# A change to a kernel

A Trainium2 kernel in raw Bass. Each change is traced through the code before it is run; then its result is given, and at the end why.

## The inputs

From the reference program:

~~~python
D_MODEL = 1024
BATCH = 1
SEQ = 1024
DEPTH = 2
CTX_LEN = 256
GRID_W = 64
N_MIXERS = 3
ROPE_BASE = 10000.0
EPS = 1e-6
BLOCK = 128
A_HEADS = 16
A_KV_HEADS = 4
A_GROUP = A_HEADS // A_KV_HEADS
A_HEAD_DIM = D_MODEL // A_HEADS
A_WIDTH = A_HEADS * A_HEAD_DIM
A_KV_WIDTH = A_KV_HEADS * A_HEAD_DIM
A_IN = 2 * A_WIDTH + 2 * A_KV_WIDTH
WINDOW = 128
B_HEADS = 16
B_NOPE = 64
B_ROPE = 32
B_V = 64
B_Q_LORA = D_MODEL // 2
B_KV_LORA = D_MODEL // 4
B_WIDTH = B_HEADS * B_V
B_IN = B_Q_LORA + B_KV_LORA + B_ROPE + B_WIDTH
C_INNER = 2 * D_MODEL
C_HEAD_DIM = 64
C_HEADS = C_INNER // C_HEAD_DIM
C_GROUPS = 4
C_HPG = C_HEADS // C_GROUPS
C_STATE = 128
C_CONV_K = 3
C_CHUNK = 128
C_CONV_DIM = C_INNER + 2 * C_GROUPS * C_STATE
C_IN = C_INNER + C_CONV_DIM + 2 * C_HEADS
DT_MIN = 1e-3
DT_MAX = 1e-1
F32 = jnp.float32
PLE_DIM = 256
RET_HEADS = 4
RET_HEAD_DIM = 128
SB_HEADS = 4
SB_HEAD_DIM = 128
RET_WIDTH = RET_HEADS * RET_HEAD_DIM
SB_WIDTH = SB_HEADS * SB_HEAD_DIM
def setup_inputs(seed=0):
    out = dict(first_inputs(seed))
    for name, value in second_inputs(seed + 1).items():
        if name != "x":
            out[name + "_2"] = value
    return out
def setup_inputs(seed=0):
    import zlib
    import numpy as np
    out = dict(_drawn_inputs(seed))
    spreads = {}
    factors = {'ctx': 3.677,
     'ada_b': 6.358,
     'norm_g': 8.0,
     'a_sink': 8.0,
     'b_q_norm': 8.0,
     'b_w_uq': 3.401,
     'b_kv_norm': 8.0,
     'rwkv_w1_2': 21.515,
     'rwkv_w2_2': 8.0,
     'rwkv_a0_2': 4.103,
     'rwkv_a1_2': 3.935,
     'rwkv_a2_2': 3.957,
     'rwkv_lnx_bias_2': 8.0}
    for name, (base, spread) in spreads.items():
        noise = np.random.default_rng([zlib.crc32(name.encode()), seed]).standard_normal(out[name].shape)
        drawn = base * np.exp(spread * noise) if base else spread * noise
        out[name] = __import__('jax').numpy.asarray(drawn.astype(out[name].dtype))
    for name, factor in factors.items():
        out[name] = (out[name] * factor).astype(out[name].dtype)
    return out
~~~

## The kernel

This version passes the check below. Parts that the changes do not touch are left out, as marked.

~~~python
import math
from contextlib import ExitStack, contextmanager
import numpy as np
import concourse.bass as bass
from concourse import mybir
from concourse.alu_op_type import AluOpType as ALU
F32 = mybir.dt.float32
ACT = mybir.ActivationFunctionType
AX = mybir.AxisListType
P = 128
D = 1024
KD = D // P
CTX_TILES, X_TILES = 2, 8
ALL_TILES = CTX_TILES + X_TILES
BANK = 512
# ... lines 16 to 47 left out
    half = R_DIM // 2
# ... lines 49 to 88 left out
class Steps:
# ... lines 90 to 101 left out
    def end(self):
# ... lines 103 to 108 left out
    def load(self, sp, names=None):
# ... lines 110 to 122 left out
class Ahead:
    def __init__(self, nc, mem, name, core, x, bank, gain, shift, rows, final=None):
# ... lines 125 to 127 left out
        self.stat = mem.enter_context(nc.sbuf_tensor(f"{name}_stat", [P, 2], F32))
# ... lines 129 to 163 left out
class Front:
    def __init__(self, nc, mem, name, core, gain, shift, psum, one_row=False, hT=None):
# ... lines 166 to 168 left out
        self.xn = mem.enter_context(nc.sbuf_tensor(f"{name}_xn", [P, D], F32))
        self.junk = self.xn if one_row else mem.enter_context(nc.sbuf_tensor(f"{name}_squares", [P, D], F32))
        self.hT = mem.enter_context(nc.sbuf_tensor(f"{name}_hT", [P, KD, P], F32)) if hT is None else hT
        self.stat = mem.enter_context(nc.sbuf_tensor(f"{name}_stat", [P, 2], F32))
        self.stat_steps = nc.alloc_semaphore(f"{name}_stat_steps")
        self.xn_made = nc.alloc_semaphore(f"{name}_xn_made")
        self.xT_made = nc.alloc_semaphore(f"{name}_xT_made")
        self.hT_made = nc.alloc_semaphore(f"{name}_hT_made")
# ... lines 177 to 212 left out
class Core:
    def __init__(self, nc, mem):
        self.x = mem.enter_context(nc.sbuf_tensor("x_rows", [P, ALL_TILES, D], F32))
        self.ident = mem.enter_context(nc.sbuf_tensor("ident", [P, P], F32))[:, :]
# ... lines 217 to 222 left out
        self.hT = mem.enter_context(nc.sbuf_tensor("columns", [P, KD, P], F32))[:, :, :]
# ... lines 224 to 237 left out
        last = pe.matmul(bank[thin_rows(k % THIN), 0:n], left[:, :, k], right[:, k, :], start=(k < THIN), stop=(k + THIN >= KD))
# ... lines 239 to 356 left out
class LaterModulation:
    WIDTH = 256
    PER = 256 // P
    CHUNKS = [(0, c) for c in range(8, 12)] + [(1, c) for c in range(12)]
# ... lines 361 to 363 left out
        self.core, self.a, self.rows_out = core, a, rows_out
# ... lines 365 to 369 left out
        self.stored = [sem(f"stored{k}") for k in range(2)]
# ... lines 371 to 442 left out
    uu, tt = halves(u), halves(tmp)
# ... lines 444 to 449 left out
def window_qkv(nc, core, a, qT, kT, v, w_q, q_in, x_in, hT, hT_dram, mask, mask_in, sink_rows, sink_in):
    name = "wq"
    NT, H, KV = ALL_TILES, A_HEADS, A_KV * A_DIM
    with ExitStack() as mem:
# ... lines 454 to 467 left out
        with nc.Block() as block:
# ... lines 469 to 511 left out
            def _(dve):
# ... lines 513 to 518 left out
                def columns(i):
                    dve.wait_ge(xT_made, i)
                    if i >= 2:
                        dve.wait_ge(kv_made, i - 1)
                        dve.wait_ge(hT_stored[i % 2], (i // 2) * 16)
                    h = hT[i % 2]
                    tt(h, xT_banks.rearrange("p (k t) -> p k t", k=KD), fan(core.gain[:, 0, cond(i), :], P), ALU.mult).then_inc(hT_steps, 1)
                    dve.wait_ge(hT_steps, (i - 1) * 2 + 1)
                    tt(h, h, fan(core.shift[:, 0, cond(i), :], P), ALU.add).then_inc(hT_steps, 1)
                split = lambda t, heads: t.rearrange("p h (a s f) -> p h a s f", a=2, s=2)
# ... lines 529 to 787 left out
def gate_and_project(nc, core, name, o, o_from, tiles, weights, late, columns, gate_rows, next_tile, next_gain, next_shift, following, later=None, final=None):
    with ExitStack() as mem:
# ... lines 790 to 795 left out
        gate_in, g_made, silu_made, og_made, ogT_made, ogT_read, y_made, y_steps = (
            nc.alloc_semaphore(f"{name}_{n}") for n in (
# ... lines 798 to 812 left out
        Y_STEPS = 2
        CHUNKS = 0 if later is None else len(later.CHUNKS)
# ... lines 815 to 1058 left out
def latent_gate_and_project(nc, core, o, w_gate, w_gate_in, t1, first_in, w_later, hT, hT_dram, w_out, gate_row, final, following):
    name = "lg"
    PAIRS = X_TILES // 2
    J = 2 * PAIRS
    with ExitStack() as mem:
# ... lines 1064 to 1070 left out
        (b22_in, pair1_in, pair2_in, pair3_in, gate_in, wo_in, scaled, t1_made, t2_made, t3_made, t4_made, silu12_made, silu22_made, silu21_made,
         og11_made, og12_made, og22_made, og21_made, ogT_made, ogT_read, x11_made, x12_made, x22_made, x21_made) = (
            nc.alloc_semaphore(f"{name}_{n}") for n in (
# ... lines 1074 to 1298 left out
def latent_projections(nc, core, a, q_dram, qr_dram, k_dram, kr_dram, v_dram, hT, hT_dram, w_cq, w_cq_in, pair0, pair0_in):
# ... lines 1300 to 1329 left out
    with ExitStack() as mem:
# ... lines 1331 to 1351 left out
        with nc.Block() as block:
            @block.sync
            def _(sp):
# ... lines 1355 to 1378 left out
                X = slice(CTX_TILES * P, ALL_TILES * P)
# ... lines 1380 to 1507 left out
            def _(dve):
# ... lines 1509 to 1514 left out
                def columns(i):
                    cond = 1 if is_ctx(i) else 0
                    dve.wait_ge(xT_made, i)
                    if i >= 2:
                        dve.wait_ge(c_made, i - 1)
                        dve.wait_ge(hT_stored[i % 2], (i // 2) * 16)
                    h = hT[i % 2]
                    tt(h, xT_banks.rearrange("p (k t) -> p k t", k=KD), fan(core.gain[:, 1, cond, :], P), ALU.mult).then_inc(hT_steps, 1)
                    dve.wait_ge(hT_steps, (i - 1) * 2 + 1)
                    tt(h, h, fan(core.shift[:, 1, cond, :], P), ALU.add).then_inc(hT_steps, 1)
# ... lines 1525 to 1670 left out
def latent_attention(nc, core, q_dram, qr_dram, k_dram, kr_dram, v_dram, o, pair0, prefetch):
# ... lines 1672 to 1677 left out
    CHUNKS = [slice(c, min(c + BANK, K)) for c in range(0, K, BANK)]
# ... lines 1679 to 1681 left out
    with ExitStack() as mem:
# ... lines 1683 to 1691 left out
        kr_in, s_made, top_made, neg_made, p_made, pT_made, o_made, oT_moved, back_made, inverse_made, back_read = (
            nc.alloc_semaphore(f"{name}_{n}") for n in (
# ... lines 1694 to 2072 left out
def stick_projections(nc, core, a, weights, hT_dram, o, qT, kT, v):
    name = "sp"
    H, W = R_HEADS, R_HEADS * R_DIM
    LAST, CHUNK = X_TILES - 1, X_TILES // 2
    order = [LAST] + list(range(LAST))
    with ExitStack() as mem:
        hT = mem.enter_context(nc.sbuf_tensor(f"{name}_hT", [P, KD, CHUNK * P], F32))
        w_v, w_g, w_q, w_k = (weights.at[f"w{n}"] for n in range(4))
        hT_in = [nc.alloc_semaphore(f"{name}_hT_in{t}") for t in range(CHUNK)]
        zv_made, zg_made, v_moved, g_moved, turned_made, turned_moved = (
            nc.alloc_semaphore(f"{name}_{n}") for n in ("zv_made", "zg_made", "v_moved", "g_moved", "turned_made", "turned_moved"))
        v_banks, g_banks, turned_banks = [core.banks(n) for n in range(2)], [core.banks(2 + n) for n in range(2)], [core.banks(4 + n) for n in range(4)]
        turns = [(c, h, which) for c in range(2) for h in range(H) for which in range(2)]
        columns = lambda t: slice(t % CHUNK * P, (t % CHUNK + 1) * P)
# ... lines 2087 to 2148 left out
def stick_breaking(nc, core, a, o, qT, kT, v, room, prefetch):
    name = "sk"
    H, N = R_HEADS, X_TILES * P
    SCALE = R_DIM ** -0.5
    CHUNK, ROWS = BANK // P, 3
# ... lines 2154 to 2157 left out
    with ExitStack() as mem:
# ... lines 2159 to 2162 left out
        (mask_in, z_made, soft_steps, relu_made, summed, arg_made, w_made, turned, moved, pv_done, o_read) = (
            nc.alloc_semaphore(f"{name}_{n}") for n in (
# ... lines 2165 to 2277 left out
def project_and_gate(nc, core, a, name, layer, o_row, weights, other, places, t4, p_rows, pT_all, rows=None, heads_in=None, last=None, final=None, following=None):
    PD = 2
    PB = 2 * BANK // (PD * P)
    PAIRS = X_TILES // 2
    J = 2 * PAIRS
    with ExitStack() as mem:
# ... lines 2284 to 2291 left out
        (p_in, o_first_in, o_rest_in, turned, turned_read, t1_made, t2_made, t3_made, t4_made, p_turned, p_moved, pp_made, pp_read,
         sig_made, out_made, x11_made, x12_made, x22_made, x21_made) = (
            nc.alloc_semaphore(f"{name}_{n}") for n in (
# ... lines 2295 to 2306 left out
        if final is not None:
            gain, stat = final[2], sb("stat", [P, 2])
            squares = final[3]
            gain_in, stat_steps, normed, stored = (nc.alloc_semaphore(f"{name}_{n}") for n in ("gain_in", "stat_steps", "normed", "stored"))
        with nc.Block() as block:
# ... lines 2312 to 2434 left out
            def _(dve):
                def t_1(j):
                    b11, _, _, b12 = weights_of(j)
                    dve.tensor_tensor(b12, b12, b11, ALU.subtract).then_inc(t1_made, 1)
                def t_2(j):
                    _, _, b22, t1 = weights_of(j)
# ... lines 2441 to 2527 left out
            def _(pe):
                def turn(j, n):
# ... lines 2530 to 2540 left out
                    src = x(i) if q >= 0 else o_row(i)
                    for k in range(KD):
                        end = pe.transpose(turn_banks(j, n)[:, k * P:(k + 1) * P], src[:, k * P:(k + 1) * P], core.ident)
                    end.then_inc(turned, 1)
                def turn_p(n):
# ... lines 2546 to 2551 left out
                    for t in range(PB):
                        for k in range(PD):
                            at = (t * PD + k) * P
                            end = pe.transpose(p_banks[:, at:at + P], p_rows[:, n * PB + t, k * P:(k + 1) * P], core.ident)
                    end.then_inc(p_turned, 1)
                def gate(m):
# ... lines 2558 to 2564 left out
                    for k in range(PD):
                        end = pe.matmul(pp_bank(m), pT_all[:, i, k * P:(k + 1) * P], wp[:, k, half * BANK:(half + 1) * BANK], start=k == 0, stop=k == PD - 1)
# ... lines 2567 to 2578 left out
                for j in range(J):
                    _, _, b22, t1 = weights_of(j)
# ... lines 2581 to 2583 left out
                    seven.pe_5(pe, j, t1)
# ... lines 2585 to 2607 left out
                        gate(4 * q + 3)
                    if j + 1 < J:
                        seven.pe_2(pe, j + 1, pair_set(j + 1)[0], weights_of(j + 1)[1])
                    if 0 <= q + 1 < PAIRS:
# ... lines 2612 to 2618 stand in the diff
    KEY_STEPS = 6
    def __init__(self, nc, mem, core, a, raw, room):
        sb = lambda n, shape: mem.enter_context(nc.sbuf_tensor(f"rs_{n}", shape, F32))
        quarter = lambda n: [room[f"w{n}"][:, 2 * r:2 * r + 2, :].rearrange("p k n -> p (k n)") for r in range(4)]
        self.core, self.a, self.raw = core, a, raw
        self.r, self.kk, self.sw, self.e1 = quarter(2)
        self.e2, self.e00, self.k0, self.b0 = quarter(3)
        self.v0, self.t1, self.k_k, self.k_a = quarter(0)
# ... lines 2627 to 2629 left out
        self.norm, self.bonus = sb("norm", [P, W_HEADS]), sb("bonus", [P, 2, W_HEADS])
        self.q = {n: nc.alloc_semaphore(f"rs_{n}") for n in self.SIGNALS}
        self.kb_in, self.v_in = ([nc.alloc_semaphore(f"rs_{n}{s}") for s in range(2)] for n in ("kb_in", "v_in"))
    def split(self, t):
        return t.rearrange("p (h d) -> p h d", h=W_HEADS)
    def borrow(self, rows):
        self.first_t1, self.first_k_k, self.first_k_a, self.first_r_k = rows
        self.sum_banks = [self.core.banks(4 + c) for c in range(2)]
    def sp_constants(self, sp):
        sp.dma_start(self.decay_upto[:, :], self.a["decay_upto"]).then_inc(self.q["upto_in"], 16)
    def sp_rows(self, sp):
        first = slice(0, P)
        sp.dma_start(self.k0, self.raw[1][first, :]).then_inc(self.kb_in[0], 16)
        sp.dma_start(self.b0, self.raw[5][first, :]).then_inc(self.kb_in[0], 16)
        sp.dma_start(self.sw, self.raw[4][first, :]).then_inc(self.q["sw_in"], 16)
        sp.dma_start(self.r, self.raw[0][first, :]).then_inc(self.q["r_in"], 16)
    def sp_gains(self, sp, places):
        a = self.a
        for dst, src in zip(places, (a["rwkv_k_k_2"][0], a["rwkv_k_a_2"][0], a["rwkv_r_k_2"][0].rearrange("h d -> (h d)"))):
# ... lines 2649 to 2660 left out
        act.activation(self.first_t1, self.b0, ACT.Identity, bias=self.minus_one[:, :]).then_inc(q["less_one"], 1)
# ... lines 2662 to 2665 left out
        act.activation(self.e2, self.core.banks(4, 2), ACT.Exp, scale=-1.0).then_inc(q["L_moved"], 1)
# ... lines 2667 to 2669 left out
    def act_norms(self, act):
        q = self.q
        act.wait_ge(q["ss_steps"], 2)
        act.activation(self.norm[:, :], self.norm[:, :], ACT.Ln).then_inc(q["ln_made"], 1)
        act.wait_ge(q["ln_made"], 1)
        act.activation(self.norm[:, :], self.norm[:, :], ACT.Exp, scale=-0.5).then_inc(q["rnorm_made"], 1)
        act.wait_ge(q["sw_in"], 16)
        act.activation(self.e00, self.sw, ACT.Exp, scale=math.exp(-0.5)).then_inc(q["own_decay"], 1)
    def dve_keys(self, dve):
        q, tt, k, kk, t1 = self.q, dve.tensor_tensor, self.k0, self.kk, self.first_t1
        dve.wait_ge(q["keys_in"], 3 * 16)
        dve.wait_ge(self.kb_in[0], 32)
        tt(kk, k, self.first_k_k, ALU.mult).then_inc(q["kk_made"], 1)
        dve.wait_ge(q["less_one"], 1)
        tt(t1, t1, self.first_k_a, ALU.mult).then_inc(q["key_steps"], 1)
        dve.wait_ge(q["key_steps"], 1)
        tt(t1, t1, k, ALU.mult).then_inc(q["key_steps"], 1)
        dve.wait_ge(q["kk_made"], 1)
        dve.wait_ge(q["key_steps"], 2)
        tt(k, k, t1, ALU.add).then_inc(q["key_steps"], 1)
    def dve_sums(self, dve):
        q = self.q
        dve.wait_ge(q["kk_squared"], 1)
        dve.tensor_reduce(self.norm[:, :], self.split(self.e00), AX.X, ALU.add).then_inc(q["ss_steps"], 1)
        dve.wait_ge(q["ss_steps"], 1)
        dve.tensor_scalar(self.norm[:, :], self.norm[:, :], 1e-24, None, ALU.max).then_inc(q["ss_steps"], 1)
    def dve_scaled(self, dve):
        q, tt, b, kk = self.q, dve.tensor_tensor, self.b0, self.kk
        dve.wait_ge(q["rnorm_made"], 1)
# ... lines 2699 to 2724 stand in the diff
    R, K, V, G, W, A = range(6)
    STREAMS = (K, R, V, G)
    J = len(STREAMS) * PAIRS
    LOW_TILES = {0: (0, 1, 2), 1: (3, 4, 5), 2: (6, 7)}
    with ExitStack() as mem:
        sb = lambda n, shape: mem.enter_context(nc.sbuf_tensor(f"{name}_{n}", shape, F32))
        hT, mixed, squares = sb("hT", [P, KD, 1 + NT * P]), sb("mixed", [P, 2, KD, 2 * P]), sb("squares", [P, D])
        t2, t3, t4 = (sb(f"t{n}", [P, HK, BANK])[:, :, :] for n in (2, 3, 4))
        norm_columns, mu, stat = sb("norm_columns", [P, KD]), sb("mu", [P, 6, KD]), sb("stat", [P, 2])
# ... lines 2734 to 2742 left out
        s11, s12, s22, s21 = (quads[:, n, :] for n in range(4))
        flat = hT[:, :, :].rearrange("p k t -> p (k t)")
        scan.borrow([flat[:, n * D:(n + 1) * D] for n in range(4)])
# ... lines 2746 to 2756 stand in the diff
        letter = {K: "k", R: "r", V: "v", G: "g"}
        stream = lambda j: STREAMS[j // PAIRS]
        halves_of = lambda j: [weights.at[f"{letter[stream(j)]}{n}"] for n in range(2)]
        arrived_of = lambda j: [weights.arrived[f"{letter[stream(j)]}{n}"] for n in range(2)]
# ... lines 2761 to 2767 left out
        with nc.Block() as block:
            @block.sync
            def _(sp):
                sp.dma_start(norm_columns[:, :], columns_of(a["norm_gain_2"][1]), allow_slow_non_contiguous=True).then_inc(small_in, 16)
                for n in range(6):
                    sp.dma_start(mu[:, n, :], columns_of(a["odd_mu_2"][0, n]), allow_slow_non_contiguous=True).then_inc(mu_in, 16)
                for m, (down, up, bias) in enumerate((("rwkv_w1_2", "rwkv_w2_2", "rwkv_w0_2"), ("rwkv_a1_2", "rwkv_a2_2", "rwkv_a0_2"))):
                    sp.dma_start(w_down[:, m, :, :], weight_blocks(a[down][0])).then_inc(lora_in, 16)
                    sp.dma_start(w_up[0:LO, m, :], a[up][0]).then_inc(lora_in, 16)
                    sp.dma_start(w_up[LO:LO + 1, m, :], a[bias][0].unsqueeze(0)).then_inc(lora_in, 16)
                scan.sp_constants(sp)
                def store(j, made, count, src, n, half, stored):
                    i = 2 * (j % PAIRS) + n
                    sp.wait_ge(made, count)
                    sp.dma_start(raw[stream(j)][i * P:(i + 1) * P, half * BANK:(half + 1) * BANK], src).then_inc(stored, 16)
                def store_low(i, m):
                    sp.wait_ge(low_moved, 2 * i + m + 1)
                    sp.dma_start(raw[(W, A)[m]][i * P:(i + 1) * P, :], low_rows[:, m, :]).then_inc(low_stored[m], 16)
                for j in range(J):
                    gated = stream(j) == G
                    q = j % PAIRS + 1
                    lows = [(i, m) for i in LOW_TILES.get(j, ()) for m in range(2)]
                    store(j, seven.c11_read, j + 1, s11, 0, 0, stored11)
                    for i, m in lows[0:2]:
                        store_low(i, m)
                    store(j, *((silu12_made, q) if gated else (seven.c12_read, j + 1)), s12, 0, 1, stored12)
                    for i, m in lows[2:3]:
                        store_low(i, m)
                    if j % PAIRS == PAIRS - 1 and j + PAIRS + 1 < J:
                        sp.wait_ge(seven.made7, j + 1)
                        weights.load(sp, [f"{letter[stream(j + PAIRS + 1)]}{n}" for n in range(2)])
                    if j == J - PAIRS - 1:
                        sp.wait_ge(seven.made7, j + 1)
                        sp.wait_ge(stored11, (PAIRS + 1) * 16)
                        sp.wait_ge(stored12, (PAIRS + 1) * 16)
                        scan.sp_rows(sp)
                    store(j, *((silu22_made, q) if gated else (seven.c22_read, j + 1)), s22, 1, 1, stored22)
                    for i, m in lows[3:5]:
                        store_low(i, m)
                    store(j, *((silu21_made, q) if gated else (seven.c21_read, j + 1)), s21, 1, 0, stored21)
# ... lines 2808 to 2811 left out
                            sp.wait_ge(low_stored[m], NT * 16)
                        weights.load(sp, ("r0", "r1"))
                    if j == J - 3:
# ... lines 2815 to 2821 stand in the diff
                for arrived in arrived_of(0):
                    pool.wait_ge(arrived, 16)
                pool.tensor_tensor(t1, t1, b11, ALU.subtract).then_inc(t1_made, 1)
                pool.wait_ge(t1_made, 1)
                pool.tensor_tensor(t2, b22, t1, ALU.subtract).then_inc(t2_made, 1)
                for j in range(J):
                    pa, pb = pair_set(j)
                    pool.wait_ge(mix_made, j + 1)
                    seven.pool_s1(pool, j, pb)
# ... lines 2831 to 2836 stand in the diff
                    act.activation(squares[:, :], x(i), ACT.Square, accum_out=stat[:, 0:1]).then_inc(stat_steps, 1)
                    act.wait_ge(stat_steps, i * 3 + 1)
                    if i:
                        act.wait_ge(xn_made, i)
# ... lines 2841 to 2854 left out
                def c11(j):
                    act.wait_ge(seven.made2, j + 1)
                    if j:
                        act.wait_ge(stored11, j * 16)
                    act.activation(s11, seven.x[j % 2], ACT.Silu if stream(j) == G else ACT.Copy).then_inc(seven.c11_read, 1)
# ... lines 2860 to 2867 left out
                for j in range(J):
# ... lines 2869 to 2895 left out
                    if j == J - 2:
                        scan.act_less_one(act)
                        scan.act_decays(act)
# ... lines 2899 to 2905 left out
            def _(dve):
# ... lines 2907 to 2912 left out
                def columns(i):
                    dve.wait_ge(xT_made, FRONT_PARTS(i + 1))
                    tt(h_at(i), first_banks(i).rearrange("p (k t) -> p k t", k=KD), fan(norm_columns[:, :], P), ALU.mult).then_inc(hT_made, 1)
                def half_columns(i, half):
                    ks = slice(half * HK, (half + 1) * HK)
                    dve.wait_ge(xT_made, FRONT_PARTS(i) + half + 1)
                    tt(h_at(i)[:, ks, :], front_bank.rearrange("p (k t) -> p k t", k=HK), fan(norm_columns[:, ks], P), ALU.mult).then_inc(hT_made, 1)
                def mix(j):
                    i = 2 * (j % PAIRS)
                    out = mixed[:, j % 2, :, :]
                    dve.wait_ge(hT_made, FRONT_PARTS(i + 2))
# ... lines 2924 to 2933 stand in the diff
                        dve.wait_ge(low_made, 2 * i)
                    tt(diff, h_at(i, 1, 1), h_at(i), ALU.subtract).then_inc(diff_made, 1)
                    dve.wait_ge(diff_made, i + 1)
                    for m, n in enumerate((W, A)):
                        if i:
                            dve.wait_ge(down_made, 2 * i)
                        tt(low_of(m), diff, fan(mu[:, n, :], P), ALU.mult).then_inc(low_steps, 1)
                        dve.wait_ge(low_steps, 2 * i + m + 1)
                        tt(low_of(m), low_of(m), h_at(i), ALU.add).then_inc(low_made, 1)
                def t_1(j):
                    for arrived in arrived_of(j):
                        dve.wait_ge(arrived, 16)
                    b11, _, _, b12 = weights_of(j)
                    tt(b12, b12, b11, ALU.subtract).then_inc(t1_made, 1)
                def t_2(j):
                    _, _, b22, t1 = weights_of(j)
                    dve.wait_ge(t1_made, j // PAIRS + 1)
                    dve.wait_ge(seven.made6, j)
                    tt(t2, b22, t1, ALU.subtract).then_inc(t2_made, 1)
                def t_3(j):
# ... lines 2954 to 2956 left out
                    tt(t3, t2, weights_of(j)[0], ALU.subtract).then_inc(t3_made, 1)
                def t_4(j):
                    if j:
                        dve.wait_ge(seven.made4, j)
                    tt(t4, weights_of(j)[1], t2, ALU.subtract).then_inc(t4_made, 1)
                def c12(j):
                    if j:
                        dve.wait_ge(stored12, j * 16)
                    seven.dve_c12(dve, j, s12)
                def c22(j):
                    if j:
                        dve.wait_ge(stored22, j * 16)
                    seven.dve_c22(dve, j, s22)
                def c21(j):
                    if j:
                        dve.wait_ge(stored21, j * 16)
                    seven.dve_c21(dve, j, s21)
                dve.memset(scan.minus_one[:, :], -1.0).then_inc(scan.q["ones_made"], 1)
                dve.memset(hT[:, :, 0:1], 0.0).then_inc(zeroed, 1)
                dve.memset(hidden[LO:LO + 1, :, :], 1.0).then_inc(ones_made, 1)
                scale(0)
# ... lines 2978 to 2987 stand in the diff
                low_mix(0)
                for j in range(J):
                    lows = LOW_TILES.get(j, ())
                    next_low = LOW_TILES.get(j + 1, (None,))[0]
                    fronts = [i for i in (EARLY + 2 * j, EARLY + 2 * j + 1) if i < NT]
                    turning, last = j % PAIRS == PAIRS - 1 and j + 1 < J, j == J - 1
# ... lines 2994 to 2996 left out
                    if j == 0:
                        t_3(0)
                        mix(1)
                    if last:
                        scan.dve_sums(dve)
# ... lines 3002 to 3006 left out
                    if j == 0:
                        t_4(0)
                    if fronts:
# ... lines 3010 to 3023 stand in the diff
                    if fronts:
                        half_columns(fronts[1], 0)
                    if len(lows) > 2:
                        low_mix(lows[2])
                    if fronts:
                        half_columns(fronts[1], 1)
# ... lines 3030 to 3037 stand in the diff
                        mix(j + 2)
                    if j == J - 2:
                        scan.dve_keys(dve)
            @block.tensor
            def _(pe):
                def turn(bank, ks):
                    for k in ks:
                        at = (k - ks[0]) * P
                        end = pe.transpose(bank[:, at:at + P], xn[:, k * P:(k + 1) * P], core.ident)
                    end.then_inc(xT_made, 1)
                def first_turn(i):
                    pe.wait_ge(xn_made, i + 1)
                    if i >= 2:
                        pe.wait_ge(hT_made, i - 1)
                    turn(first_banks(i), range(KD))
                def half_turn(i, half):
                    pe.wait_ge(xn_made, i + 1)
                    pe.wait_ge(hT_made, FRONT_PARTS(i) + half)
                    turn(front_bank, range(half * HK, (half + 1) * HK))
                def down(i):
# ... lines 3058 to 3060 left out
                    else:
                        pe.wait_ge(hT_made, EARLY)
                        pe.wait_ge(lora_in, 6 * 16)
                        pe.wait_ge(ones_made, 1)
                    for m in range(2):
                        for k in range(KD):
                            end = pe.matmul(down_bank[0:LO, m * P:(m + 1) * P], w_down[:, m, k, :], low_of(m)[:, k, :], start=(k == 0), stop=(k == KD - 1))
                        end.then_inc(down_made, 1)
                def up(i, m):
                    pe.wait_ge(hidden_made, 2 * i + m + 1)
                    if 2 * i + m:
                        pe.wait_ge(low_moved, 2 * i + m)
                    for c in range(0, D, BANK):
# ... lines 3074 to 3080 stand in the diff
                    seven.pe_1(pe, j, pair_set(j)[0], weights_of(j)[0])
                for i in range(2):
                    first_turn(i)
                begin(0)
# ... lines 3085 to 3087 left out
                for j in range(J):
                    lows = LOW_TILES.get(j, ())
                    fronts = [i for i in (EARLY + 2 * j, EARLY + 2 * j + 1) if i < NT]
                    _, _, b22, t1 = weights_of(j)
# ... lines 3092 to 3094 left out
                    seven.pe_5(pe, j, t1)
# ... lines 3096 to 3137 left out
class LastOutput:
    def __init__(self, nc, mem, core):
        H, N = W_HEADS, W_DIM
# ... lines 3141 to 3146 left out
        self.summed, self.mean_made, self.dev_made, self.dev_squared, self.var_made, self.ln_made, self.rstd_made, self.y_steps, self.y_done = (
            nc.alloc_semaphore(f"last_{n}") for n in ("summed", "mean_made", "dev_made", "dev_squared", "var_made", "ln_made", "rstd_made", "y_steps", "y_done"))
# ... lines 3149 to 3179 left out
def rwkv_scan(nc, core, a, raw, y_dram, scan, last_output, load_weights, heads_in):
    name = "rs"
    NT, H, N, PAIRS, CHUNKS = X_TILES, W_HEADS, W_DIM, W_HEADS // 2, P // W_CHUNK
# ... lines 3183 to 3186 left out
    with ExitStack() as mem:
        sb = lambda n, shape: mem.enter_context(nc.sbuf_tensor(f"{name}_{n}", shape, F32))
        row = lambda n: sb(n, [P, D])
        r, kk, sw, e1, e2, t1 = scan.r, scan.kk, scan.sw, scan.e1, scan.e2, scan.t1
        squares, dev, lnx_g, mean, var, ln_eps = (last_output.squares, last_output.dev, last_output.lnx_g, last_output.mean, last_output.var, last_output.ln_eps)
        k, b, v, e0 = [scan.k0, scan.k1], [scan.b0, row("b1")[:, :]], [scan.v0, scan.v1], [scan.e00, row("e01")[:, :]]
# ... lines 3193 to 3202 left out
        eC, bonus, norm = sb("eC", [P, 2, PAIRS, CHUNKS]), scan.bonus, scan.norm
# ... lines 3204 to 3210 left out
        KEY_STEPS, FIRST_STEPS, Y_STEPS = 6, 8, 3
# ... lines 3212 to 3219 left out
            eng.tensor_tensor(kk, k[s], k_k, ALU.mult).then_inc(q["kk_made"], 1)
            eng.wait_ge(q["less_one"], i + 1)
            eng.tensor_tensor(t1, t1, k_a, ALU.mult).then_inc(q["key_steps"], 1)
            eng.wait_ge(q["key_steps"], i * KEY_STEPS + 1)
            eng.tensor_tensor(t1, t1, k[s], ALU.mult).then_inc(q["key_steps"], 1)
            eng.wait_ge(q["kk_made"], i + 1)
            eng.wait_ge(q["key_steps"], i * KEY_STEPS + 2)
            eng.tensor_tensor(k[s], k[s], t1, ALU.add).then_inc(q["key_steps"], 1)
        def bonus_rows(eng, i):
            eng.wait_ge(q["r_in"], 16 * (i + 1))
            eng.wait_ge(q["key_steps"], i * KEY_STEPS + 3)
            eng.tensor_tensor(t1, r, r_k, ALU.mult).then_inc(q["key_steps"], 1)
            eng.wait_ge(q["key_steps"], i * KEY_STEPS + 4)
            eng.tensor_tensor(t1, t1, k[i % 2], ALU.mult).then_inc(q["bonus_rows"], 1)
        def scale_rows(eng, i):
            s = i % 2
            eng.wait_ge(q["rnorm_made"], i + 1)
            eng.tensor_tensor(heads(kk), heads(kk), fan(norm[:, :], N), ALU.mult).then_inc(q["key_steps"], 1)
            eng.wait_ge(q["key_steps"], i * KEY_STEPS + 5)
            eng.tensor_tensor(b[s], kk, b[s], ALU.mult).then_inc(q["key_steps"], 1)
            eng.wait_ge(q["own_decay"], i + 1)
            eng.wait_ge(q["L_moved"], (i + 1) * 2)
            eng.tensor_tensor(e0[s], e1, e0[s], ALU.mult).then_inc(q["before_made"], 1)
            eng.wait_ge(q["before_made"], i + 1)
            eng.tensor_tensor(e0[s], kk, e0[s], ALU.mult).then_inc(q["x_ready"], 1)
            eng.wait_ge(q["key_steps"], (i + 1) * KEY_STEPS)
            eng.tensor_tensor(b[s], b[s], e2, ALU.mult).then_inc(q["x_ready"], 1)
            eng.tensor_tensor(e1, r, e1, ALU.mult).then_inc(q["x_ready"], 1)
            eng.wait_ge(q["bonus_rows"], i + 1)
            eng.tensor_tensor(k[s], k[s], e2, ALU.mult).then_inc(q["x_ready"], 1)
        with nc.Block() as block:
            @block.sync
            def _(sp):
                at = lambda i: slice(i * P, (i + 1) * P)
                def load_keys(i):
                    sp.dma_start(k[i % 2], raw[1][at(i), :]).then_inc(kb_in[i % 2], 16)
                    sp.dma_start(b[i % 2], raw[5][at(i), :]).then_inc(kb_in[i % 2], 16)
                def load_values(i):
                    sp.dma_start(v[i % 2], raw[2][at(i), :]).then_inc(v_in[i % 2], 16)
                def load_decays(i):
                    sp.dma_start(sw, raw[4][at(i), :]).then_inc(q["sw_in"], 16)
                def load_queries(i):
                    sp.dma_start(r, raw[0][at(i), :]).then_inc(q["r_in"], 16)
                def load_gates(i):
                    sp.dma_start(g, raw[3][at(i), :]).then_inc(q["g_in"], 16)
                param = lambda n: a[n][0].partition_broadcast(P)
                scan.sp_gains(sp, (k_k, k_a, r_k))
                for dst, src in ((decay_of[:, :], a["decay_of"]), (masks[:, :, 0, :], a["chunk_masks"]),
                                 (masks[:, :, 1, :], a["chunk_masks"]), (first_level[:, :, :], a["first_level"]), (chunk_ident[:, :], a["chunk_ident"]),
# ... lines 3269 to 3274 stand in the diff
                for i in range(NT):
                    if i + 1 < NT:
                        sp.wait_ge(q["LC_made"], i + 1)
                        sp.wait_ge(q["own_decay"], i + 1)
# ... lines 3279 to 3282 left out
                        sp.wait_ge(q["x_ready"], i * 4 + 3)
                        load_queries(i + 1)
                    else:
                        sp.wait_ge(q["LC_made"], NT)
                        sp.wait_ge(q["t_made"], NT * ITEMS)
                        sp.wait_ge(q["bonus_made"], NT)
                        sp.wait_ge(q["s_prod"], (NT - 1) * CHUNKS)
                        load_weights(sp)
                    if i:
                        if i + 1 < NT:
                            sp.wait_ge(q["y_prod"], i)
                            sp.wait_ge(q["y_started"], 2 * i - 1)
                            load_values(i + 1)
                        sp.wait_ge(q["y_done"], i)
                        sp.dma_start(y_dram[at(i - 1), :], y).then_inc(q["stored"], 16)
# ... lines 3298 to 3300 left out
                sp.wait_ge(q["stored"], (NT - 1) * 16)
                sp.dma_start(scan.heads, y_dram.rearrange("(t p) d -> p t d", p=P)[:, 0:2, :]).then_inc(heads_in, 16)
                sp.wait_ge(q["g_in"], NT * 16)
            @block.gpsimd
            def _(pool):
                tt = pool.tensor_tensor
                pool.wait_ge(q["keys_in"], KEY_CONSTS * 16)
                pool.wait_ge(q["params_in"], CONSTS * 16)
                def start_output(i):
                    pool.wait_ge(v_in[i % 2], 16 * (i // 2 + 1))
# ... lines 3311 to 3316 stand in the diff
                def finish_output(i):
                    pool.wait_ge(q["rstd_made"], i + 1)
                    tt(heads(dev[:, :]), heads(dev[:, :]), fan(var[:, :], N), ALU.mult).then_inc(q["y_steps"], 1)
# ... lines 3320 to 3322 left out
                    pool.wait_ge(q["y_started"], 2 * i + 2)
                    tt(y, y, dev[:, :], ALU.add).then_inc(q["y_steps"], 1)
                    pool.wait_ge(q["y_steps"], i * Y_STEPS + 3)
                    pool.wait_ge(q["g_in"], 16 * (i + 1))
                    tt(y, y, g, ALU.mult).then_inc(q["y_done"], 1)
                for i in range(NT):
                    if i + 1 < NT:
                        keys(pool, i + 1)
                    if i:
                        pool.wait_ge(q["first_steps"], (i + 1) * FIRST_STEPS)
                        start_output(i - 1)
                    if i + 1 < NT:
                        bonus_rows(pool, i + 1)
# ... lines 3336 to 3340 left out
            def _(act):
# ... lines 3342 to 3354 left out
                def less_one(i):
# ... lines 3356 to 3427 left out
                    dve.tensor_reduce(norm[:, :], heads(e0[i % 2]), AX.X, ALU.add).then_inc(q["ss_steps"], 1)
                    dve.wait_ge(q["ss_steps"], i * 2 + 1)
                    dve.tensor_scalar(norm[:, :], norm[:, :], 1e-24, None, ALU.max).then_inc(q["ss_steps"], 1)
                def bonus_sums(i):
                    dve.wait_ge(q["bonus_rows"], i + 1)
                    dve.tensor_reduce(bonus[:, i % 2, :], heads(t1), AX.X, ALU.add).then_inc(q["bonus_made"], 1)
# ... lines 3434 to 3454 left out
                    steps = Steps(dve, q["first_steps"], FIRST_STEPS // 2, 0, i * FIRST_STEPS + half * (FIRST_STEPS // 2))
# ... lines 3456 to 3514 left out
            def _(pe):
                at = lambda h: slice((h % 2) * N, (h % 2 + 1) * N)
                head = lambda h: slice(h * N, (h + 1) * N)
                split = lambda h: slice((h % 2) * BANK + (h // 2) * N, (h % 2) * BANK + (h // 2 + 1) * N)
# ... lines 3519 to 3525 left out
                def turn_rows(i, n):
                    src = (e0[i % 2], b[i % 2], e1, k[i % 2])[n // 2]
# ... lines 3528 to 3684 left out
def program(nc, a, out):
    with ExitStack() as mem:
# ... lines 3687 to 3693 left out
        room = rooms.enter_context(nc.sbuf_tensor("first_weights", [P, KD, BANK], F32))
        both = ExitStack()
        mem.enter_context(both)
        hT = [core.hT, both.enter_context(nc.sbuf_tensor("other_columns", [P, KD, P], F32))[:, :, :]]
        cq_in = nc.alloc_semaphore("latent_w_cq_in")
        with ExitStack() as layer:
            o = layer.enter_context(nc.sbuf_tensor("window_o", [P, ALL_TILES, D], F32))
            window_hT = nc.dram_tensor("window_hT_rows", [ALL_TILES - 2, P, KD, P], F32, kind="Internal").ap()
            gate_tiles = [ALL_TILES - 2, ALL_TILES - 1] + list(range(ALL_TILES - 2))
            columns = Columns(nc, "window_columns", hT, [None, None] + [window_hT[t] for t in range(ALL_TILES - 2)])
# ... lines 3704 to 3761 left out
        even.at.update({f"w{n}": rooms.enter_context(nc.sbuf_tensor(f"room{n}", [P, KD, width], F32)) for n in range(1, 4)})
        weights, room = even, even.at
        with ExitStack() as layer:
# ... lines 3765 to 3784 left out
            with ExitStack() as held:
                weights.at["wp"] = held.enter_context(nc.sbuf_tensor("output0_wp", [P, 2, D], F32))
# ... lines 3787 to 3789 left out
        raw = nc.dram_tensor("rwkv_raw", [6, X_TILES * P, D], F32, kind="Internal").ap()
        y = nc.dram_tensor("rwkv_y", [X_TILES * P, D], F32, kind="Internal").ap()
        scan = FirstRows(nc, rooms, core, a, raw, room)
        with stage(nc):
            rwkv_projections(nc, core, a, raw, first, room, scan)
        with ExitStack() as layer:
# ... lines 3796 to 3802 left out
            weights.at["wg1"] = layer.enter_context(nc.sbuf_tensor("output1_wg1", [P, KD, BANK], F32))
# ... lines 3804 to 3829 left out
~~~

## The check

Each version is built for the chip and then run in the instruction-level simulator with its race detector on. The run must end, and the outputs must be finite and agree with the reference within bounds. A version can fail by a data race, a semaphore race, a deadlock, NaN or inf, wrong values, a read of memory that it has not written, or a refusal by the build. The simulator fills memory that was never written with NaN and refuses most reads of bytes that still belong to an earlier tile.

## Change 1, to the kernel above

~~~diff
--- before.py
+++ after.py
@@ -2612,7 +2612,7 @@
                         gate(4 * (q + 1))
 class FirstRows:
     SIGNALS = ("upto_in", "keys_in", "params_in", "ones_made", "r_in", "sw_in", "g_in", "stored", "L_made", "L_moved", "before_made", "own_decay", "kk_made", "less_one",
-               "key_steps", "kk_squared", "ss_steps", "ln_made", "rnorm_made", "bonus_rows", "bonus_made", "x_ready", "y_started", "t_made", "t_moved",
+               "key_steps", "kk_squared", "ss_steps", "ln_made", "rnorm_made", "bonus_step", "bonus_rows", "bonus_made", "x_ready", "y_started", "t_made", "t_moved",
                "LC_made", "eC_made", "a_made", "a_masked", "l_made", "g_prod", "g_moved", "first_steps", "z_made", "z_moved", "join_made",
                "joined", "hm_made", "hm_moved", "tg_made", "tg_moved", "u_made", "u_moved", "y_state", "s_prod", "s_summed", "s_moved",
                "y_prod", "summed", "mean_made", "dev_made", "dev_squared", "var_made", "act_steps", "rstd_made", "y_steps", "y_done")
@@ -2699,26 +2699,32 @@
         dve.wait_ge(q["key_steps"], 3)
         tt(self.split(kk), self.split(kk), fan(self.norm[:, :], W_DIM), ALU.mult).then_inc(q["key_steps"], 1)
         dve.wait_ge(q["key_steps"], 4)
-        tt(b, kk, b, ALU.mult).then_inc(q["key_steps"], 1)
+        tt(b, kk, b, ALU.mult).then_inc(q["key_steps"], 2)
+    def dve_before(self, dve):
+        q = self.q
+        dve.wait_ge(q["own_decay"], 1)
+        dve.wait_ge(q["L_moved"], 2)
+        dve.tensor_tensor(self.e00, self.e1, self.e00, ALU.mult).then_inc(q["before_made"], 1)
     def dve_decayed(self, dve):
         q, tt, b, kk, e0, e1 = self.q, dve.tensor_tensor, self.b0, self.kk, self.e00, self.e1
-        dve.wait_ge(q["own_decay"], 1)
-        dve.wait_ge(q["L_moved"], 2)
-        tt(e0, e1, e0, ALU.mult).then_inc(q["before_made"], 1)
         dve.wait_ge(q["before_made"], 1)
         tt(e0, kk, e0, ALU.mult).then_inc(q["x_ready"], 1)
-        dve.wait_ge(q["key_steps"], 5)
+        dve.wait_ge(q["key_steps"], self.KEY_STEPS)
         tt(b, b, self.e2, ALU.mult).then_inc(q["x_ready"], 1)
         dve.wait_ge(q["r_in"], 16)
         tt(e1, self.r, e1, ALU.mult).then_inc(q["x_ready"], 1)
+    def pool_bonus(self, pool):
+        q, t1 = self.q, self.first_t1
+        pool.wait_ge(q["r_in"], 16)
+        pool.wait_ge(q["key_steps"], 3)
+        pool.tensor_tensor(t1, self.r, self.first_r_k, ALU.mult).then_inc(q["bonus_step"], 1)
+        pool.wait_ge(q["bonus_step"], 1)
+        pool.tensor_tensor(t1, t1, self.k0, ALU.mult).then_inc(q["bonus_rows"], 1)
     def dve_bonus(self, dve):
-        q, tt, k, t1 = self.q, dve.tensor_tensor, self.k0, self.first_t1
-        tt(t1, self.r, self.first_r_k, ALU.mult).then_inc(q["key_steps"], 1)
-        dve.wait_ge(q["key_steps"], self.KEY_STEPS)
-        tt(t1, t1, k, ALU.mult).then_inc(q["bonus_rows"], 1)
+        q, k = self.q, self.k0
         dve.wait_ge(q["bonus_rows"], 1)
-        tt(k, k, self.e2, ALU.mult).then_inc(q["x_ready"], 1)
-        dve.tensor_reduce(self.bonus[:, 0, :], self.split(t1), AX.X, ALU.add).then_inc(q["bonus_made"], 1)
+        dve.tensor_tensor(k, k, self.e2, ALU.mult).then_inc(q["x_ready"], 1)
+        dve.tensor_reduce(self.bonus[:, 0, :], self.split(self.first_t1), AX.X, ALU.add).then_inc(q["bonus_made"], 1)
 def rwkv_projections(nc, core, a, raw, weights, room, scan):
     name = "rp"
     LO, PAIRS, NT = LORA, X_TILES // 2, X_TILES
@@ -2746,11 +2752,12 @@
         seven = Seven(nc, mem, f"{name}_seven", [core.banks(n) for n in range(4)])
         (small_in, mu_in, lora_in, zeroed, ones_made, stat_steps, xn_made, xT_made, hT_made, mix_steps, mix_made, diff_made, low_steps, low_made, down_made,
          hidden_made, up_made, low_moved, t1_made, t2_made, t3_made, t4_made, silu12_made, silu22_made, silu21_made,
-         stored11, stored12, stored22, stored21) = (nc.alloc_semaphore(f"{name}_{n}") for n in (
+         stored11, stored12, stored22, stored21, first_steps, first_mixed) = (nc.alloc_semaphore(f"{name}_{n}") for n in (
              "small_in", "mu_in", "lora_in", "zeroed", "ones_made", "stat_steps", "xn_made", "xT_made", "hT_made", "mix_steps", "mix_made", "diff_made", "low_steps",
              "low_made", "down_made", "hidden_made", "up_made", "low_moved", "t1_made", "t2_made", "t3_made", "t4_made", "silu12_made", "silu22_made", "silu21_made",
-             "stored11", "stored12", "stored22", "stored21"))
+             "stored11", "stored12", "stored22", "stored21", "first_steps", "first_mixed"))
         low_stored = [nc.alloc_semaphore(f"{name}_low_stored{m}") for m in range(2)]
+        scan.rows_stored, scan.all_stored = (stored11, stored12, stored22, stored21), J * 16
         x = lambda i: core.x[:, i + CTX_TILES, :]
         h_at = lambda i, n=1, back=0: hT[:, :, 1 + i * P - back:1 + (i + n) * P - back]
         pair_set = lambda j: [mixed[:, j % 2, :, n * P:(n + 1) * P] for n in range(2)]
@@ -2815,7 +2822,7 @@
                         sp.wait_ge(mix_made, J)
                         scan.sp_gains(sp, (scan.first_k_k, scan.first_k_a, scan.first_r_k))
                 for stored in (stored11, stored12, stored22, stored21):
-                    sp.wait_ge(stored, J * 16)
+                    sp.wait_ge(stored, (J - 1) * 16)
             @block.gpsimd
             def _(pool):
                 b11, _, b22, t1 = weights_of(0)
@@ -2831,6 +2838,7 @@
                     seven.pool_s2(pool, j, pa)
                     seven.pool_s4(pool, j, pa)
                     seven.pool_s3(pool, j, pa, pb)
+                scan.pool_bonus(pool)
             @block.scalar
             def _(act):
                 def norm(i):
@@ -2924,10 +2932,18 @@
                     if j >= 2:
                         dve.wait_ge(seven.made4, j - 1)
                     tt(out, h_at(i, 2, 1), h_at(i, 2), ALU.subtract).then_inc(mix_steps, 1)
-                    dve.wait_ge(mix_steps, j + 1)
+                    dve.wait_ge(mix_steps, j)
                     for k in range(KD):
                         end = dve.scalar_tensor_tensor(out[:, k, :], out[:, k, :], mu[:, stream(j), k:k + 1], h_at(i, 2)[:, k, :], ALU.mult, ALU.add)
                     end.then_inc(mix_made, 1)
+                def mix_first(i):
+                    out = mixed[:, 0, :, i * P:(i + 1) * P]
+                    dve.wait_ge(hT_made, i + 1)
+                    tt(out, h_at(i, 1, 1), h_at(i), ALU.subtract).then_inc(first_steps, 1)
+                    dve.wait_ge(first_steps, i + 1)
+                    for k in range(KD):
+                        end = dve.scalar_tensor_tensor(out[:, k, :], out[:, k, :], mu[:, stream(0), k:k + 1], h_at(i)[:, k, :], ALU.mult, ALU.add)
+                    end.then_inc(first_mixed if i == 0 else mix_made, 1)
                 def low_mix(i):
                     dve.wait_ge(hT_made, FRONT_PARTS(i + 1))
                     if i:
@@ -2978,10 +2994,11 @@
                 dve.wait_ge(small_in, 16)
                 columns(0)
                 scale(1)
-                columns(1)
                 dve.wait_ge(zeroed, 1)
                 dve.wait_ge(mu_in, 6 * 16)
-                mix(0)
+                mix_first(0)
+                columns(1)
+                mix_first(1)
                 for i in range(2, EARLY):
                     scale(i)
                     columns(i)
@@ -3010,14 +3027,15 @@
                         half_columns(fronts[0], 1)
                     if last:
                         scan.dve_scaled(dve)
+                    if turning:
+                        t_1(j + 1)
                     c12(j)
                     if fronts:
                         scale(fronts[1])
                     if turning:
-                        t_1(j + 1)
                         t_2(j + 1)
                     if last:
-                        scan.dve_decayed(dve)
+                        scan.dve_before(dve)
                     c22(j)
                     if turning:
                         t_3(j + 1)
@@ -3030,8 +3048,10 @@
                     if next_low is not None:
                         low_mix(next_low)
                     if last:
+                        scan.dve_decayed(dve)
+                    c21(j)
+                    if last:
                         scan.dve_bonus(dve)
-                    c21(j)
                     if turning:
                         t_4(j + 1)
                     if j + 2 < J:
@@ -3074,7 +3094,10 @@
                         end = pe.matmul(up_banks[:, c:c + BANK], hidden[:, m, :], w_up[:, m, c:c + BANK], start=True, stop=True)
                     end.then_inc(up_made, 1)
                 def begin(j):
-                    pe.wait_ge(mix_made, j + 1)
+                    if j:
+                        pe.wait_ge(mix_made, j + 1)
+                    else:
+                        pe.wait_ge(first_mixed, 1)
                     if j % PAIRS == 0:
                         for arrived in arrived_of(j):
                             pe.wait_ge(arrived, 16)
@@ -3269,6 +3292,8 @@
                                  (levels[:, :, :], a["levels"]), (lnx_g[:, :], param("rwkv_lnx_gain_2")), (lnx_b, param("rwkv_lnx_bias_2"))):
                     sp.dma_start(dst, src).then_inc(q["params_in"], 16)
                 load_values(0)
+                for stored in scan.rows_stored:
+                    sp.wait_ge(stored, scan.all_stored)
                 load_gates(0)
                 load_keys(1)
                 load_values(1)
@@ -3311,6 +3336,9 @@
                     pool.wait_ge(q["bonus_made"], i + 1)
                     if i:
                         pool.wait_ge(q["stored"], i * 16)
+                    else:
+                        for stored in scan.rows_stored:
+                            pool.wait_ge(stored, scan.all_stored)
                     tt(heads(y), heads(v[i % 2]), fan(bonus[:, i % 2, :], N), ALU.mult).then_inc(q["y_started"], 1)
                     pool.wait_ge(q["y_started"], 2 * i + 1)
                     tt(y, y, lnx_b, ALU.add).then_inc(q["y_started"], 1)
~~~

### Trace

1. Hunks in order.
 - SIGNALS gains `bonus_step`.
 - `FirstRows`: the product into `b` adds 2 to `key_steps`. `dve_before` is split from `dve_decayed`, and the bonus products move to Pool (`first_t1`, `r`, `first_r_k`, `k0`).
 - Two new semaphores, `first_steps` and `first_mixed`. `scan.rows_stored` and `scan.all_stored = J*16` are set.
 - SP's closing waits fall from `J*16` to `(J-1)*16`.
 - Pool calls `scan.pool_bonus(pool)` after its loop.
 - `mix` waits `mix_steps >= j`. `mix_first(i)` is new and writes `mixed[:, 0]` by halves.
 - The prologue becomes `mix_first(0)`, `columns(1)`, `mix_first(1)`.
 - DVE loop: `t_1(j+1)` goes before `c12`, `dve_before` takes the old place of `dve_decayed`, `dve_decayed` goes before `c21`, and `dve_bonus` after it.
 - PE `begin(0)` waits `first_mixed` instead of `mix_made`.
 - `rwkv_scan`: SP and Pool wait for `rows_stored`.

2. `key_steps`. `dve_keys` brings it to 3 and the scaling of `kk` to 4. Then `tt(b, kk, b, ALU.mult).then_inc(q["key_steps"], 2)` makes 6. `dve_decayed` waits `self.KEY_STEPS` = 6, which only that increment can complete. In the scan, tile 1 first waits `1*6+1` = 7, so the base is as before. The Trainium skill's overview states that compute semaphores step by 1, which leaves some doubt about a step of 2. `then_inc` takes the amount as an argument, and no printed line or message refuses 2. This stays a small residual.

3. `pool_bonus`. It waits `r_in` 16 and `key_steps` 3. Is `first_r_k` loaded? Step 1 of `key_steps` is issued only after DVE waited `keys_in` at `3*16`, so yes, transitively. Is `t1` free? Its last DVE reader is `tt(k, k, t1, ALU.add)`, which is step 3. `k0` is final at the same step. The second Pool product waits `bonus_step` 1, so its read of `t1` is ordered even across Q7 cores. All operands are SBUF, so Pool may touch them.

4. `dve_bonus`. It overwrites `k` after `bonus_rows` 1, that is after Pool's read, and `tensor_reduce` reads `first_t1` after the same wait. Can it deadlock? Pool reaches `pool_bonus` after its strand for j=15. DVE waits only after `c21(15)`, so no printed Pool input comes from behind that wait. Pool's read of `r` is over before `bonus_rows`, hence before the block ends and before `load_queries(1)`. Closed.

5. `dve_before` stands where the same two waits and product stood. `own_decay` comes from ACT after `ss_steps` 2, which `dve_sums` supplies earlier in the iteration. `dve_decayed` then waits `before_made` 1. `x_ready` still rises in the order e0, b, e1, k to 4, the value from which the scan's formula `i*4+3` counts.

6. `mix_first`. Trip 0: `columns(0)` has raised `hT_made` to 1. `h_at(0,1,1)` starts at column 0, cleared under `zeroed`, and `mu` is covered by `mu_in`. The subtraction raises `first_steps` to 1, waited as `i + 1`. The eight products then fill `mixed[:, 0, :, 0:128]`, and the last raises `first_mixed`. Trip 1: `hT_made` 2, `first_steps` 2, columns 128 to 255, `mix_made` 1. Shapes agree: `[P, KD, P]` throughout.

7. Counts after that. `mix(1)` makes `mix_steps` 1 and waits 1. `mix(7)` waits 7 and `mix(15)` waits 15. `mix_made` is 1 from `mix_first(1)` plus 15, so 16 = J, which the gain load's `mix_made, J` requires. Could Pool read half 0 unordered? Pool waits `mix_made`, incremented by a later DVE instruction than half 0's products, and DVE is a FIFO whose second half also waited on `first_steps` 2.

8. PE `begin(0)`. `seven.pe_1(pe, j, pair_set(j)[0], weights_of(j)[0])` reads only half 0, so `first_mixed` suffices. Does the early start meet `first_banks(1)`, which `columns(1)` may still be reading? `Seven` has `core.banks(n) for n in range(4)`. The definition of `first_banks` is left out, so overlap is not shown. `first_turn(1)` precedes `begin(0)` on PE and needs `scale(1)`, issued before `mix_first(0)`, so there is no cycle.

9. `t_1(j+1)` before `c12(j)`. At j=3 it needs the r weights. Their load lies after the s21 store in SP's loop body. In the passing code `t_1(4)` preceded `c22(3)`, and the s22 and s21 stores of trip 3 wait on `c22` and `c21`. A load in trip 3 would therefore already have been a cycle, so it belongs to an earlier trip. V loads in trip 3 for use at j=7, and G in trip 7 for j=11. `t_2(j+1)` still waits `t1_made`. Closed.

10. SP's weakened wait, J = 16. Could 240 be met by parts of two DMAs? ACT's `act.wait_ge(stored11, j * 16)` at j=15 needs 240 before `s11` is rewritten, and store 15 follows that. `c12`, `c22` and `c21` have the same guards. Store 15 is therefore alone in flight, and 240 already belongs to stores 0 to 14. No ambiguity.

11. What does store 15 race with? In DRAM it writes `raw[G]` rows of tiles 6 and 7. The scan's `load_gates(0)` reads tile 0, and later gate loads follow SP's wait for 256. `load_values(0)` reads V, stored by j=8. Closed.

12. In SBUF, store 15 still reads `quads` after the block. The definition of `quads` and the scan's row layout are left out. The new guards stand before the loads of g, k1, b1 and v1 and before Pool's first write of `y`. Constants such as `masks` are loaded ahead of them, so these guards would not cover an overlap there. No printed address shows one.

13. Lifetime of `stored11` and its three mates. They are allocated inside `with stage(nc):` and waited for in `rwkv_scan`. If `stage` clears or frees semaphores on exit, the last increments would race with the clear. The body of `stage` is left out, so this cannot be settled either way. `nc.alloc_semaphore` itself is not scoped by the printed `ExitStack`. It is the greatest unresolved risk.

14. Every visible order closes: the Pool bonus by `key_steps` 3 and `bonus_rows`, the split mix by `first_mixed` and `mix_made`, and the stores by the 256 waits. The riskiest new access is the in-flight fourth-stream store outliving its block, guarded by `sp.wait_ge(stored, scan.all_stored)` and Pool's copy of it. No certain fault follows from printed lines. The forecast is a pass, with a semaphore race at the stage boundary as the main alternative and an SBUF data race next.

Verdict before the run: it passes the check (chance of passing: 55 in 100).

### Result

The version failed with a semaphore race.

~~~text
SemaphoreRace: Pool (I-23206) clears semaphore 242:rp_stored11 from 256 to 0 but is not ordered after these increments of it, which may then land after it:
  SP (I-21076) (incremented it to 256)
~~~

## Trying a fix

Step 13 found this. Pool I-23206 clears `rp_stored11`, while SP I-21076 supplies its 256th count and SP's closing wait covers only 240. All four stored semaphores share the slip. The last stores need a signal allocated before `stage`, as `FirstRows` signals are.

~~~diff
--- before.py
+++ after.py
@@ -2613,5 +2613,5 @@
 class FirstRows:
     SIGNALS = ("upto_in", "keys_in", "params_in", "ones_made", "r_in", "sw_in", "g_in", "stored", "L_made", "L_moved", "before_made", "own_decay", "kk_made", "less_one",
-               "key_steps", "kk_squared", "ss_steps", "ln_made", "rnorm_made", "bonus_step", "bonus_rows", "bonus_made", "x_ready", "y_started", "t_made", "t_moved",
+               "key_steps", "kk_squared", "ss_steps", "ln_made", "rnorm_made", "bonus_step", "bonus_rows", "bonus_made", "x_ready", "y_started", "t_made", "t_moved", "rows_stored",
                "LC_made", "eC_made", "a_made", "a_masked", "l_made", "g_prod", "g_moved", "first_steps", "z_made", "z_moved", "join_made",
                "joined", "hm_made", "hm_moved", "tg_made", "tg_moved", "u_made", "u_moved", "y_state", "s_prod", "s_summed", "s_moved",
@@ -2758,5 +2758,4 @@
              "stored11", "stored12", "stored22", "stored21", "first_steps", "first_mixed"))
         low_stored = [nc.alloc_semaphore(f"{name}_low_stored{m}") for m in range(2)]
-        scan.rows_stored, scan.all_stored = (stored11, stored12, stored22, stored21), J * 16
         x = lambda i: core.x[:, i + CTX_TILES, :]
         h_at = lambda i, n=1, back=0: hT[:, :, 1 + i * P - back:1 + (i + n) * P - back]
@@ -2784,8 +2783,9 @@
                     sp.dma_start(w_up[LO:LO + 1, m, :], a[bias][0].unsqueeze(0)).then_inc(lora_in, 16)
                 scan.sp_constants(sp)
+                q_stored = scan.q["rows_stored"]
                 def store(j, made, count, src, n, half, stored):
                     i = 2 * (j % PAIRS) + n
                     sp.wait_ge(made, count)
-                    sp.dma_start(raw[stream(j)][i * P:(i + 1) * P, half * BANK:(half + 1) * BANK], src).then_inc(stored, 16)
+                    sp.dma_start(raw[stream(j)][i * P:(i + 1) * P, half * BANK:(half + 1) * BANK], src).then_inc(q_stored if j == J - 1 else stored, 16)
                 def store_low(i, m):
                     sp.wait_ge(low_moved, 2 * i + m + 1)
@@ -3293,6 +3293,5 @@
                     sp.dma_start(dst, src).then_inc(q["params_in"], 16)
                 load_values(0)
-                for stored in scan.rows_stored:
-                    sp.wait_ge(stored, scan.all_stored)
+                sp.wait_ge(q["rows_stored"], 4 * 16)
                 load_gates(0)
                 load_keys(1)
@@ -3338,6 +3337,5 @@
                         pool.wait_ge(q["stored"], i * 16)
                     else:
-                        for stored in scan.rows_stored:
-                            pool.wait_ge(stored, scan.all_stored)
+                        pool.wait_ge(q["rows_stored"], 4 * 16)
                     tt(heads(y), heads(v[i % 2]), fan(bonus[:, i % 2, :], N), ALU.mult).then_inc(q["y_started"], 1)
                     pool.wait_ge(q["y_started"], 2 * i + 1)
~~~

Each stage semaphore now ends at 240, which SP waits for before the clear. The four last stores bring `rows_stored` to 64, and only all four together meet the scan's waits. One more semaphore is allocated; number 242 shows the supply near 256, so exhaustion is possible. An SBUF race between the stores in flight and scan constants, whose addresses are left out, may also have been hidden. Both weigh less than the direct ordering gained. Chance of passing: 73 in 100.

The patched version passed the check.

The run confirms the race gone and no second fault caught, though the version was not run on a chip. It cures the fault and gives up none of the overlap; no hunk was tested alone. The clear's place rests on the left-out body of `stage`. The forecast's "Each stage semaphore now ends at 240" is false: only the four stored semaphores do; `mix_made` ends at 16. The feared shortage of semaphores did not occur.

## Why change 1 failed

The deciding rule is the message's: a clear must be ordered after every increment of its semaphore that was issued before it. Before the change the closing wait stood at `J * 16`, so each stored semaphore was drained before its stage ended.

A chip would likely be harmed (not run). After the clear at most 16 of that store's own increments can still land, so the scan's waits for the full count would hang, unless the number had been given out again and increments meant for another signal filled the count. The Trainium skill's DMA page says each engine posts its +1 only once its data lands, so a late increment is real.

The trace in hindsight. Step 13 named the right place and then called it unsettled. Step 14 went wrong by counting "the stores by the 256 waits" as closed, which assumed that a count of `stored11` survives into `rwkv_scan`.

The printed code argued against that. `rwkv_projections` runs inside `with stage(nc):`, while the signals that the scan shares come from `FirstRows`, built before it. `rwkv_projections` alone allocates 31 names in one tuple and the other functions add their own, whereas the skill's overview gives 256 semaphores per NeuronCore, so reuse was probable.

Step 10 holds: at 240 only store 15 can be in flight. Steps 11 and 12 then followed that store's data, and only step 13 asked what becomes of its semaphore. The residual doubts of steps 2 and 12 did not matter in the check: the patched version keeps the increment of 2 and places its guards at the same points.

To carry over. When a change leaves a DMA in flight past the end of a stage, check that its completion semaphore is allocated outside that stage and that every semaphore of the stage has reached its full count before the end.
